# A change to a kernel

A Trainium2 kernel in raw Bass. Each change is traced through the code before it is run; then its result is given, and at the end why.

## The inputs

From the reference program:

~~~python
D_MODEL = 1024
BATCH = 1
SEQ = 512
DEPTH = 2
DEC_BATCH = 8
DEC_SEQ = 8
PAST_LEN = 1024
PAGE_SIZE = 128
D_A = D_MODEL // 2
CONV_W = 3
HD_B = 64
D_B = D_MODEL // 2
H_B = D_B // HD_B
R_W = 64
R_A = 64
R_G = 128
N_SHIFT = 3 * D_B + R_W + R_A + R_G
LNX_EPS = 64e-5
H_C = 4
DH_C = 64
Q_W = 2 * H_C * DH_C
K_W = 2 * H_C * DH_C
D_C = H_C * 2 * DH_C
SUBLN_EPS = 1e-5
Q_BLOCK = 128
N_IN = 3 * D_A + N_SHIFT + Q_W + K_W + D_C + 3 * D_MODEL
D_FF = 2816
NORM_EPS = 1e-6
kernel_name = 'hybrid_conv_rwkv7_diffattn_decoder_step'
~~~

The reference program's inputs, by name, type and shape:

~~~text
x_prompt: float32 [1, 512, 1024]
x_sample: float32 [8, 8, 1024]
cache_k: float32 [2, 80, 128, 8, 64]
cache_v: float32 [2, 80, 128, 4, 128]
state_wkv: float32 [2, 8, 8, 64, 64]
state_shift: float32 [2, 8, 1792]
state_conv: float32 [2, 8, 2, 512]
page_table: int32 [8, 8]
ffn1_norm: float32 [2, 1024]
ffn1_w_gate: float32 [2, 1024, 2816]
ffn1_w_up: float32 [2, 1024, 2816]
ffn1_w_down: float32 [2, 2816, 1024]
mix_norm: float32 [2, 1024]
w_in: float32 [2, 1024, 7936]
conv_w: float32 [2, 3, 512]
tm_mu: float32 [2, 1792]
w_up_w: float32 [2, 64, 512]
w0: float32 [2, 512]
a_up_w: float32 [2, 64, 512]
a0: float32 [2, 512]
g_up_w: float32 [2, 128, 512]
k_k: float32 [2, 512]
k_a: float32 [2, 512]
r_k: float32 [2, 8, 64]
lnx_w: float32 [2, 512]
lnx_b: float32 [2, 512]
lam_q1: float32 [2, 64]
lam_k1: float32 [2, 64]
lam_q2: float32 [2, 64]
lam_k2: float32 [2, 64]
subln_w: float32 [2, 128]
w_branch_a: float32 [2, 512, 1024]
w_branch_b: float32 [2, 512, 1024]
w_branch_c: float32 [2, 512, 1024]
w_out: float32 [2, 1024, 1024]
ffn2_norm: float32 [2, 1024]
ffn2_w_gate: float32 [2, 1024, 2816]
ffn2_w_up: float32 [2, 1024, 2816]
ffn2_w_down: float32 [2, 2816, 1024]
final_norm: float32 [1024]
~~~

## The kernel

This version passes the check below. Parts that the changes do not touch are left out, as marked.

~~~python
import math
from contextlib import ExitStack
import numpy as np
import concourse.bass as bass
from concourse import mybir
F32 = mybir.dt.float32
F32R = mybir.dt.float32r
I32 = mybir.dt.int32
ALU = mybir.AluOpType
ACT = mybir.ActivationFunctionType
AX = mybir.AxisListType
ds = bass.ds
P = 128
L = 2
D = 1024
KD = D // P
# ... lines 17 to 19 left out
ORDER = (0, 4, 1, 5, 2, 6, 3, 7)
TP, NB, TS = 512, 8, 8
NS = NB * TS
NT = TP + NS
NH = NT // 2
# ... lines 25 to 81 left out
    first = np.where(tt < TP, tt % W == 0, tt % TS == 0)
# ... lines 83 to 91 left out
class Steps:
    def __init__(self, sem, stage, book, new):
        self.sem, self.stage, self.book, self.new = sem, stage, book, new
        self.n, self.per, self.it, self.start = 0, 0, None, 0
        self.credit = book.get((stage, "per"), 0)
    def loop(self, it):
        if self.it is None:
# ... lines 99 to 105 left out
    def did(self, ins, name=None):
        ins.then_inc(self.sem, 1)
        self.n += 1
        if name is not None:
            assert self.new.get((self.stage, name), self.n) == self.n, (self.stage, name)
            self.new[(self.stage, name)] = self.n
    def own(self, eng):
        v = self.credit + self.n
        if self.it is not None:
# ... lines 115 to 118 left out
    def at(self, name):
        return self.credit + self.book.get((self.stage, name), 1)
    def wait(self, eng, name, it=0):
# ... lines 122 to 126 left out
class Weights:
    def __init__(self, core, steps, given):
        self.core = core
        self.A, self.V, self.Q = steps
# ... lines 131 to 134 left out
        self.freed = [None] * 5
# ... lines 136 to 138 left out
    def load(self, j, src):
        self.landed[j] += 1
        self.loads.append((j, src, self.freed[j]))
# ... lines 142 to 145 left out
    def plain(self, key, src):
# ... lines 147 to 149 left out
        self.freed[j] = f"lo{key}"
        self.block(key, self.core.raw_block[j][:, 0:src.shape[1], :], j, count)
    def send(self, sp, upto):
        core = self.core
        for n in range(self.sent, upto):
            j, src, free = self.loads[n]
            if n >= self.given:
                if free is not None:
# ... lines 158 to 160 left out
    def high(self, act):
# ... lines 162 to 166 left out
        if j is not None:
            act.wait_ge(self.core.block_in[j], count)
        if made is not None:
# ... lines 170 to 186 left out
class Sevens:
    def __init__(self, core, weights, steps, tag, before):
        self.core, self.weights, self.tag, self.before = core, weights, tag, before
        self.A, self.V, self.Q, self.G = steps
        self.at = {}
    def pair(self, p, parity, left, right, plain=False):
        w, raw = self.weights, self.core.raw_block
        j22 = 3 + parity
        n11 = w.load(0, left[:, 0:4, :])
        n22 = w.load(j22, right[:, 4:8, :])
        n12 = w.load(1, right[:, 0:4, :])
        n21 = w.load(2, left[:, 4:8, :])
        if plain:
            w.freed[0], w.freed[1], w.freed[2], w.freed[j22] = (f"lo{n}_{p}" for n in ("B11", "B12", "B21", "B22"))
        else:
            w.freed[0], w.freed[1], w.freed[2], w.freed[j22] = f"t1_{p}", f"loT1_{p}", f"t4_{p}", f"loB22_{p}"
        self.at[p] = (n11, n12, n21, n22, j22)
    def block(self, p, name):
        w, core = self.weights, self.core
        n11, n12, n21, n22, j22 = self.at[p]
        key = f"{name}_{p}"
        if name == "B11":
            w.block(key, core.raw_block[0][:], 0, n11)
        elif name == "B12":
            w.block(key, core.raw_block[1][:], 1, n12)
        elif name == "B21":
            w.block(key, core.raw_block[2][:], 2, n21)
        elif name == "B22":
            w.block(key, core.raw_block[j22][:], j22, n22)
        elif name == "T1":
            w.block(key, core.raw_block[1][:], made=f"t1_{p}")
# ... lines 218 to 221 left out
        else:
            w.block(key, core.t2[:], made=f"t4_{p}")
    def blocks(self, first, count):
        for p in range(first, first + count):
            self.block(p, "B11")
            if p > first:
                self.block(p - 1, "T4")
                self.block(p - 1, "B22")
            for name in ("B21", "T2", "T1", "T3"):
                self.block(p, name)
    def plain_blocks(self, p):
        for name in ("B11", "B12", "B21", "B22"):
# ... lines 234 to 237 left out
    def sums_t31(self, dve, p):
        core, V = self.core, self.V
        n11, n12, n21, n22, j22 = self.at[p]
        raw = core.raw_block
        dve.wait_ge(core.block_in[1], n12)
        dve.wait_ge(core.block_in[j22], n22)
        if self.before_it(p) is not None:
            dve.wait_ge(V.sem, V.at(f"loT3_{self.before_it(p)}"))
        V.did(dve.tensor_tensor(core.t3[:], raw[j22][:], raw[1][:], ALU.subtract), f"t3_{p}")
        dve.wait_ge(core.block_in[0], n11)
        V.did(dve.tensor_tensor(raw[1][:], raw[1][:], raw[0][:], ALU.subtract), f"t1_{p}")
    def sum_t2(self, dve, p):
        core, V = self.core, self.V
        j22 = self.at[p][4]
        if self.before_it(p) is not None:
            dve.wait_ge(V.sem, V.at(f"loT4_{self.before_it(p)}"))
        dve.wait_ge(V.sem, V.at(f"t1_{p}"))
        V.did(dve.tensor_tensor(core.t2[:], core.raw_block[1][:], core.raw_block[j22][:], ALU.subtract), f"t2_{p}")
    def open_pair(self, dve, p):
        self.sums_t31(dve, p)
        self.sum_t2(dve, p)
    def scalar_first(self, act):
        for _ in range(2):
            self.weights.high(act)
    def vector_first(self, dve):
        for _ in range(2):
            self.weights.low(dve)
    def sum_t4(self, dve, p):
        core, V = self.core, self.V
        dve.wait_ge(core.block_in[2], self.at[p][2])
        dve.wait_ge(V.sem, V.at(f"loT2_{p}"))
        V.did(dve.tensor_tensor(core.t2[:], core.t2[:], core.raw_block[2][:], ALU.add), f"t4_{p}")
    def left(self, name):
        core = self.core
        if name[0] == "A":
            c0, t = 4 * (name[2] == "2"), slice(NH * (name[1] == "2"), NH * (name[1] == "2") + NH)
# ... lines 274 to 276 left out
    def product(self, pe, p, name, left, out, start, ready=None):
        core = self.core
        pe.wait_ge(self.V.sem, self.V.at(f"lo{name}_{p}"))
        w_hi, w_lo = self.weights.pieces(f"{name}_{p}")
        operand = self.left(left)
        for c in range(4):
            if ready is not None:
# ... lines 284 to 289 left out
    def y(self, p):
        return self.core.E[1][:, p % 2, 0:NH]
    def x(self):
        return self.core.D[0][:, 0, 0:NH]
    def z(self):
        return self.core.D[0][:, 1, 0:NH]
    def p4(self, pe, p):
        pe.wait_ge(self.A.sem, self.A.at(f"u3_{p}"))
        self.product(pe, p, "T4", "A22", self.y(p), False)
    def p3(self, pe, p):
        pe.wait_ge(self.V.sem, self.V.at(f"c22_{p}"))
# ... lines 301 to 312 stand in the diff
            for c in range(4):
                if not given:
                    pe.wait_ge(V.sem, V.at(f"{tag}lo{c0 + c}"))
                for half in range(2):
                    t, o = slice(half * NH, half * NH + NH), out[:, half, 0:NH]
                    pe.matmul(o, w_hi[:, c, :], core.h_hi[:, c0 + c, t], start=(c0 + c == 0), stop=False)
                    pe.matmul(o, w_hi[:, c, :], core.h_lo[:, c0 + c, t], start=False, stop=False)
                    mm = pe.matmul(o, w_lo[:, c, :], core.h_hi[:, c0 + c, t], start=False, stop=(c0 + c == KD - 1))
            self.Q.did(mm, f"used{name}_{p}")
# ... lines 322 to 328 stand in the diff
            self.p4(pe, p - 1)
            self.p3(pe, p - 1)
            pe.wait_ge(V.sem, V.at(f"g1_{p - 1}"))
        else:
            pe.wait_ge(V.sem, V.at(before))
        self.product(pe, p, "B21", "A12", self.x(), True)
        pe.wait_ge(self.A.sem, self.A.at(f"s1_{p}"))
        self.product(pe, p, "T2", "S2", self.y(p), False,
                     (lambda c: pe.wait_ge(V.sem, V.at(f"{tag}slo{c}"))) if second else None)
# ... lines 338 to 342 left out
    def plain_act(self, act, carried, tables):
        core, tag, ahead = self.core, self.tag, lambda: self.weights.high(act)
        if not carried:
            ahead()
            vec = self.own_vec
            for q in range(4):
# ... lines 349 to 359 stand in the diff
        if carried:
            ahead()
    def plain_dve(self, dve, carried, gate, up, scaled):
        core, V, tag, p = self.core, self.V, self.tag, self.first
        ahead = lambda: self.weights.low(dve)
        two = lambda t: t.rearrange("p (b t) -> p b t", b=2)
# ... lines 366 to 389 stand in the diff
            act.wait_ge(self.V.sem, self.V.at(f"g1_{p - 1}"))
        self.A.did(act.activation(self.s1[:], self.y(p), ACT.Copy), f"s1_{p}")
    def copy_u2(self, act, p):
# ... lines 393 to 400 left out
    def c22(self, dve, p, out):
        dve.wait_ge(self.A.sem, self.A.at(f"u3_{p}"))
        dve.wait_ge(self.Q.sem, self.Q.at(f"usedT1_{p}"))
        self.V.did(dve.tensor_tensor(out, self.z(), self.u3[:], ALU.add), f"c22_{p}")
    def c12(self, dve, p, out):
        dve.wait_ge(self.A.sem, self.A.at(f"u2_{p}"))
        dve.wait_ge(self.Q.sem, self.Q.at(f"usedB22_{p}"))
        self.V.did(dve.tensor_tensor(out, self.z(), self.u2[:], ALU.add), f"c12_{p}")
    def g1(self, dve, p, out):
        dve.wait_ge(self.A.sem, self.A.at(f"s1_{p}"))
        dve.wait_ge(self.Q.sem, self.Q.at(f"usedB21_{p}"))
        self.V.did(dve.tensor_tensor(out, self.x(), self.s1[:], ALU.add), f"g1_{p}")
    def g2(self, dve, p, out):
        dve.wait_ge(self.Q.sem, self.Q.at(f"usedT4_{p}"))
        self.V.did(dve.tensor_tensor(out, self.y(p), self.core.rstd[:, NH:NT], ALU.mult), f"g2_{p}")
class FeedForward(Sevens):
    def __init__(self, core, l, which, weights, steps, first, tag, next_tag, before, next_vec, last=False, own_vec=None):
        super().__init__(core, weights, steps, tag, before)
        self.l, self.first, self.next_tag, self.next_vec, self.last = l, first, next_tag, next_vec, last
# ... lines 420 to 424 left out
        self.s1, self.u2, self.u3 = (tile(n, [P, NH]) for n in ("s1", "u2", "u3"))
        self.gate = [tile(f"gate{i}", [P, NT]) for i in range(2)]
        self.sil, self.up, self.prod = (tile(n, [P, NT]) for n in ("sil", "up", "prod"))
# ... lines 428 to 432 left out
        for h in range(2):
# ... lines 434 to 440 left out
            for j, c in enumerate(ORDER):
                for b, (lo, hi) in enumerate(self.parts):
                    weights.plain(self.down(h, j, b), wd[:, h * HF + lo:h * HF + hi, cols(c)])
                    if j == b == 0:
# ... lines 445 to 451 stand in the diff
        self.weights.send(sp, self.sends)
    def down_block(self, pe, h, j, b):
        out = self.core.D[1 - j % 2]
        lo, hi = self.parts[b]
        key = self.down(h, j, b)
        V = self.V
        if b == 0:
            if j >= 2:
                pe.wait_ge(V.sem, V.at(f"ev{self.tag}{h}_{j - 2}"))
            elif j == 1:
                pe.wait_ge(V.sem, V.at(f"c12_{self.first + h * HF + HF - 1}"))
            elif h == 1:
                pe.wait_ge(V.sem, V.at(f"ev{self.tag}0_{KD - 2}"))
        pe.wait_ge(V.sem, V.at(f"lo{key}"))
        w_hi, w_lo = self.weights.pieces(key)
        for c in range(lo, hi):
            if j == 0:
                pe.wait_ge(V.sem, V.at(f"{self.tag}a{h}_{c}"))
            for half in range(2):
                t, o = slice(half * NH, half * NH + NH), out[:, half, 0:NH]
# ... lines 472 to 475 left out
    def tensor(self, pe):
        core = self.core
        for h in range(2):
            p0 = self.first + h * HF
            for q in range(HF):
                if h == q == 0:
                    self.plain_pair(pe, p0, self.tag == "given")
                else:
                    self.turn(pe, p0 + q, f"ev{self.tag}0_{KD - 1}" if q == 0 else f"c12_{p0}" if (h, q) == (0, 1) else "pair")
# ... lines 485 to 490 left out
    def silu(self, act, p):
        act.wait_ge(self.V.sem, self.V.at(f"g2_{p}"))
        if p > self.first:
            act.wait_ge(self.V.sem, self.V.at(f"prod_{p - 1}"))
        self.A.did(act.activation(self.sil[:], self.gate[p % 2][:], ACT.Silu), f"silu_{p}")
# ... lines 496 to 499 left out
    def scalar(self, act, carried):
        core, ahead = self.core, lambda: self.weights.high(act)
        for h in range(2):
            p0 = self.first + h * HF
            for q in range(HF):
                p = p0 + q
                if h == q == 0:
                    self.plain_act(act, carried, "silu_and_others")
# ... lines 508 to 530 left out
            for j in range(KD):
                for b in range(3):
# ... lines 533 to 539 left out
                    if h == 1 and b == 2 and j >= 3 and j % 2 and not self.last:
                        core.sums_hi(act, j // 2 - 1, self.A, self.G, self.next_tag)
        ahead()
        self.end_act(act, KD - 1)
    def end_act(self, act, j):
        core, c = self.core, ORDER[j]
        act.wait_ge(self.V.sem, self.V.at(f"ev{self.tag}1_{j}"))
# ... lines 547 to 549 left out
    def times_up(self, dve, h, q):
# ... lines 551 to 555 left out
        self.V.did(dve.tensor_tensor(self.prod[:], self.up[:], self.sil[:], ALU.mult), f"prod_{p}")
# ... lines 557 to 561 left out
    def add_down(self, dve, h, j):
        core = self.core
        dve.wait_ge(self.Q.sem, self.Q.at(f"used{self.down(h, j, 2)}"))
        xs = core.x[:, ORDER[j], :].rearrange("p (b t) -> p b t", b=2)
        self.V.did(dve.scalar_tensor_tensor(xs, core.D[1 - j % 2][:, :, 0:NH], 0.5, xs, ALU.mult, ALU.add),
                   f"ev{self.tag}{h}_{j}")
    def vector(self, dve, carried, follow):
        core, V, ahead = self.core, self.V, lambda: self.weights.low(dve)
        r = core.rstd
        one, two = (slice(0, NH), slice(NH, NT))
        for h in range(2):
            p0 = self.first + h * HF
            for q in range(HF):
                p = p0 + q
                gate, last_gate = self.gate[p % 2], self.gate[1 - p % 2]
                if h == q == 0:
                    self.plain_dve(dve, carried, gate[:], self.up[:], False)
                    continue
                if q and p > self.first + 1:
                    self.sums_t31(dve, p)
                    ahead()
                    self.c22(dve, p - 1, self.up[:, two])
                    self.sum_t2(dve, p)
                    ahead()
                    self.g2(dve, p - 1, last_gate[:, two])
                    ahead()
# ... lines 588 to 593 stand in the diff
                ahead()
                dve.wait_ge(V.sem, V.at(f"g1_{p}"))
                V.did(dve.tensor_tensor(gate[:, one], gate[:, one], r[:, one], ALU.mult), f"g1r_{p}")
                ahead()
# ... lines 598 to 603 left out
            self.c22(dve, p, self.up[:, two])
            ahead()
            self.g2(dve, p, self.gate[p % 2][:, two])
            ahead()
            self.c12(dve, p, self.up[:, one])
            for j in range(KD):
                for b in range(3):
# ... lines 611 to 614 left out
                    if (j, b) == (KD - 1, 2) and h == 0:
                        self.open_pair(dve, p + 1)
# ... lines 617 to 622 left out
                    if h == 1 and j and b == 2:
                        core.tail_acc(dve, j - 1, self.A, V, self.next_tag)
                        if j >= 3 and j % 2 and not self.last:
                            core.sums_lo(dve, j // 2 - 1, self.A, V, self.next_tag)
# ... lines 627 to 633 left out
    def pool(self, pool, carried):
        core = self.core
        if not carried:
            for q in range(4):
                core.sums(pool, q, self.A, self.G, self.tag)
        for p in range(self.first, self.first + 2 * HF):
# ... lines 640 to 642 left out
            self.G.did(pool.tensor_tensor(self.sil[:], self.sil[:], core.rstd[:], ALU.mult), f"gr_{p}")
# ... lines 644 to 646 left out
class Project(Sevens):
    def __init__(self, core, l, runs, dest, weights, steps, first, tag, before, spills):
        super().__init__(core, weights, steps, tag, before)
        self.l, self.first, self.dest, self.spills, self.next_tag = l, first, dest, spills, None
        tile = core.region(f"project{l}", core.r0)
        self.s1, self.u2, self.u3 = (tile(n, [P, NH]) for n in ("s1", "u2", "u3"))
# ... lines 653 to 655 left out
        for q in range(self.pairs):
            left, right = (win[:, :, c * P:(c + 1) * P] for c in tiles[2 * q:2 * q + 2])
            self.pair(first + q, q % 2, left, right, q == 0)
# ... lines 659 to 661 left out
        self.block(first + self.pairs - 1, "B22")
        self.sends = len(weights.loads)
    def sync(self, sp):
        core, V = self.core, self.V
# ... lines 666 to 670 left out
        sp.wait_ge(V.sem, V.at(f"loB22_{last}"))
        sp.wait_ge(V.sem, V.at(f"loT1_{last}"))
# ... lines 673 to 683 left out
    def scalar(self, act, carried):
        ahead = lambda: self.weights.high(act)
        self.plain_act(act, carried, None)
# ... lines 687 to 702 left out
    def tile(self, p, s):
        return self.dest[:, 2 * (p - self.first) + s, :]
    def vector(self, dve, carried, follow):
        V, ahead = self.V, lambda: self.weights.low(dve)
        r = self.core.rstd
        one, two = (slice(0, NH), slice(NH, NT))
        def scale(p, s, t):
            out = self.tile(p, s)[:, t]
            V.did(dve.tensor_tensor(out, out, r[:, t], ALU.mult))
        self.plain_dve(dve, carried, self.tile(self.first, 0), self.tile(self.first, 1), True)
        for p in range(self.first + 1, self.first + self.pairs):
            later = p > self.first + 1
            if later:
                self.sums_t31(dve, p)
                ahead()
                self.c22(dve, p - 1, self.tile(p - 1, 1)[:, two])
                self.sum_t2(dve, p)
                ahead()
                self.g2(dve, p - 1, self.tile(p - 1, 0)[:, two])
                ahead()
# ... lines 723 to 728 stand in the diff
            ahead()
            dve.wait_ge(V.sem, V.at(f"g1_{p}"))
            scale(p, 0, one)
            ahead()
# ... lines 733 to 736 left out
        self.c22(dve, p, self.tile(p, 1)[:, two])
        self.g2(dve, p, self.tile(p, 0)[:, two])
# ... lines 739 to 741 left out
    def pool(self, pool, carried):
        pass
class Merge:
    def __init__(self, core, l, y, y_hi, y_lo, m_hi, m_lo, tile, weights, steps, next_tag, next_vec):
        self.core, self.l, self.weights = core, l, weights
        self.y, self.y_hi, self.y_lo, self.m_hi, self.m_lo = y, y_hi, y_lo, m_hi, m_lo
        self.A, self.V, self.Q, self.G = steps
        self.gates = [tile(f"gate{i}", [P, 3, NT]) for i in range(3)]
# ... lines 750 to 755 left out
        for n in range(self.branches):
            weights.plain(f"br{n}", wb[n % 3][:, :, n // 3 * P:(n // 3 + 1) * P])
            self.sends.append(len(weights.loads))
        for j, c in enumerate(ORDER):
# ... lines 760 to 766 stand in the diff
        for n in range(self.branches):
            self.weights.send(sp, self.sends[n])
            for c in {2: (0,), 3: (1, 2)}.get(n, ()):
                self.gates_for(sp, c)
# ... lines 771 to 773 left out
    def products(self, pe, key, hi, lo, out, first, last, ready):
        pe.wait_ge(self.V.sem, self.V.at(f"lo{key}"))
        w_hi, w_lo = self.weights.pieces(key)
        for c in range(4):
            if ready is not None:
                ready(c)
            for half in range(2):
                t, o = slice(half * NH, half * NH + NH), out[:, half, 0:NH]
                pe.matmul(o, w_hi[:, c, :], hi[:, c, t], start=(first and c == 0), stop=False)
                pe.matmul(o, w_hi[:, c, :], lo[:, c, t], start=False, stop=False)
                mm = pe.matmul(o, w_lo[:, c, :], hi[:, c, t], start=False, stop=(last and c == 3))
        self.Q.did(mm, f"used{key}")
    def tensor(self, pe):
        core, V = self.core, self.V
        for n in range(self.branches):
# ... lines 789 to 801 stand in the diff
        ahead = lambda: self.weights.high(act)
        def open_gates(c):
            act.wait_ge(core.gates_in[c % 3], 16 * (c // 3) + 16)
            A.did(act.activation(self.gates[c % 3][:], self.gates[c % 3][:], ACT.Sigmoid), f"open{c}")
        open_gates(0)
        for n in range(self.branches):
            ahead()
            if n % 3 == 2:
                c = n // 3
                act.wait_ge(V.sem, V.at(f"acc{c}"))
                A.did(act.activation(self.m_hi[:, c, :], self.acc[:], ACT.Copy), f"mhi{c}")
# ... lines 813 to 816 left out
        for j in range(KD):
            for b in range(2):
# ... lines 819 to 821 left out
                if b == 1 and j >= 3 and j % 2:
                    core.sums_hi(act, j // 2 - 1, A, self.G, self.next_tag)
        ahead()
        self.end_act(act, KD - 1)
    def end_act(self, act, j):
        core, c = self.core, ORDER[j]
        act.wait_ge(self.V.sem, self.V.at(f"evm{j}"))
# ... lines 829 to 831 left out
        core = self.core
        rows = core.gates_d.rearrange("p (b c) t -> p b c t", b=3)
        act.dma_start(self.gates[c % 3][:], rows[:, :, c, :]).then_inc(core.gates_in[c % 3], 16)
    def scalar_first(self, act):
        for _ in range(2):
            self.weights.high(act)
        for i in range(CB):
            if i == 0:
                act.wait_ge(self.core.late, 48 * (self.l + 1))
            self.A.did(act.activation(self.y_hi[1][:, i, :], self.y[:, CB + i, :], ACT.Copy), f"yhi{CB + i}")
        act.preload_act_table_set("sigmoid_and_others")
    def rest_y(self, dve, b, i):
        if b == 1:
            dve.wait_ge(self.A.sem, self.A.at(f"yhi{CB + i}"))
        self.V.did(dve.tensor_tensor(self.y_lo[b][:, i, :], self.y[:, b * CB + i, :], self.y_hi[b][:, i, :].bitcast(F32),
# ... lines 847 to 854 left out
                self.rest_y(dve, b, i)
    def vector(self, dve, carried, follow):
        core, A, V, Q = self.core, self.A, self.V, self.Q
        two = lambda t: t.rearrange("p (a t) -> p a t", a=2)
# ... lines 859 to 865 stand in the diff
                if c:
                    dve.wait_ge(V.sem, V.at(f"mlo{c - 1}"))
                V.did(dve.tensor_tensor(two(self.acc[:]), out, two(self.gates[c % 3][:, b, :]), ALU.mult), f"evb{n}")
                return
            if b == 2:
                dve.wait_ge(V.sem, V.at(f"ab{c}"))
            V.did(dve.tensor_tensor(two(self.part[:]), out, two(self.gates[c % 3][:, b, :]), ALU.mult), f"evb{n}")
            dve.wait_ge(V.sem, V.at(f"evb{n}"))
            V.did(dve.tensor_tensor(self.acc[:], self.acc[:], self.part[:], ALU.add), f"ab{c}" if b == 1 else f"acc{c}")
        def rest(n):
            c, b = divmod(n, 3)
            if b == 2:
                dve.wait_ge(A.sem, A.at(f"mhi{c}"))
                V.did(dve.tensor_tensor(self.m_lo[c // 4][:, c % 4, :], self.acc[:], self.m_hi[:, c, :].bitcast(F32), ALU.subtract),
                      f"mlo{c}")
        def add_out(j):
            dve.wait_ge(Q.sem, Q.at(f"usedout{j}_1"))
# ... lines 883 to 889 stand in the diff
            ahead()
            if n:
                rest(n - 1)
        for j in range(KD):
            for b in range(2):
# ... lines 895 to 902 left out
                elif j:
                    core.tail_acc(dve, j - 1, A, V, self.next_tag)
                    if j >= 3 and j % 2:
                        core.sums_lo(dve, j // 2 - 1, A, V, self.next_tag)
# ... lines 907 to 910 left out
    def pool(self, pool, carried):
        for q in range(4):
            self.core.sums(pool, q, self.A, self.G, self.next_tag)
class Core:
    def __init__(self, nc, ctx, io, book):
# ... lines 916 to 925 left out
        self.pe_steps, self.act_steps = sem("pe_steps"), sem("act_steps")
        self.dve_steps, self.pool_steps = sem("dve_steps"), sem("pool_steps")
# ... lines 928 to 944 left out
        at = BASE
# ... lines 946 to 959 left out
        self.rstd = fixed("norm_rstd", [P, NT])
        assert at <= BASE + 5120
        at = BASE + 5120
# ... lines 963 to 975 left out
        s_bytes = 4 * 4 * 4 * NH
# ... lines 977 to 982 left out
        self.s_hi = self.place("s_hi", [P, 4, 4, NH], self.s_at, F32R)
        self.s_lo = self.place("s_lo", [P, 4, 4, NH], self.s_at + s_bytes, F32R)
        self.s_raw = self.place("s_raw", [P, 4, 4, NH], self.s_at + s_bytes)
# ... lines 986 to 989 left out
        self.D = [ctx.enter_context(nc.psum_tensor(f"dense{s}", [P, 2, 512], F32)) for s in range(2)]
        self.E = [ctx.enter_context(nc.psum_tensor(f"extra{s}", [P, 2, 512], F32)) for s in range(2)]
# ... lines 992 to 995 left out
        def tile(name, shape, dt=F32):
            t = self.place(f"{prefix}_{name}", shape, here[0], dt)
            here[0] += (4 * int(np.prod(shape[1:])) + 31) // 32 * 32
            assert here[0] <= LIMIT, (prefix, name, here[0])
            return t
        tile.at = here
# ... lines 1002 to 1015 left out
        for i, (sem, n) in enumerate(sems):
# ... lines 1017 to 1028 left out
    def products(self, pe, k, s, hi, lo, out, bank_use=None, first=True, last=True, ready=None):
        pe.wait_ge(self.w_split, 2 * k + s + 3)
        if bank_use is not None:
            pe.wait_ge(self.evac[bank_use[0]], bank_use[1])
        chunks = hi.shape[1]
        for c in range(chunks):
            if ready is not None:
                ready(c)
            w_hi, w_lo = self.whi[s][:, c, :], self.wlo[s][:, c, :]
            for half in range(2):
                t = slice(half * NH, (half + 1) * NH)
                o = out[:, half, 0:NH]
                pe.matmul(o, w_hi, hi[:, c, t], start=(first and c == 0), stop=False)
                pe.matmul(o, w_hi, lo[:, c, t], start=False, stop=False)
                mm = pe.matmul(o, w_lo, hi[:, c, t], start=False, stop=(last and c == chunks - 1))
        mm.then_inc(self.mm_done, 1)
# ... lines 1045 to 1057 left out
    def fill_products(self, pe, units):
        for k in range(units):
# ... lines 1060 to 1062 left out
            for c in range(KD):
                w_hi, w_lo = self.whi[k % 2][:, c, :], self.wlo[k % 2][:, c, :]
                for half in range(2):
                    t = slice(half * NH, (half + 1) * NH)
                    o = self.D[1][:, half, 0:NH]
# ... lines 1068 to 1073 left out
    def fill_out(self, dve, k, stage):
# ... lines 1075 to 1077 left out
        two = lambda t: t.rearrange("p (a t) -> p a t", a=2)
        dve.tensor_tensor(two(stage[k % 2][:]), self.D[1][:, :, 0:NH], two(self.rstd[:]), ALU.mult).then_inc(self.f_out, 1)
# ... lines 1080 to 1082 left out
    def fill_queue(self, sp, l, first, units, stage, late=False):
# ... lines 1084 to 1093 left out
    def chase(eng, split, segments):
        k0 = 0
        for n, (pairs, unroll, finish, enter, *written) in enumerate(segments):
# ... lines 1097 to 1104 left out
            if enter is not None:
# ... lines 1106 to 1119 left out
    def sums(self, pool, q, A, G, tag):
        s = lambda i: self.s_raw[:, i, q, :]
        pool.wait_ge(A.sem, A.at(f"{tag}part{q + 4}"))
        G.did(pool.tensor_tensor(s(3), s(2), s(3), ALU.add), f"{tag}s1{q}")
# ... lines 1124 to 1128 left out
        G.did(pool.tensor_tensor(s(1), s(1), s(0), ALU.add), f"{tag}s4{q}")
    def sums_hi(self, act, q, A, G, tag):
        act.wait_ge(G.sem, G.at(f"{tag}s4{q}"))
        A.did(act.activation(self.s_hi[:, :, q, :], self.s_raw[:, :, q, :], ACT.Copy), f"{tag}shi{q}")
    def sums_lo(self, dve, q, A, V, tag):
        dve.wait_ge(A.sem, A.at(f"{tag}shi{q}"))
        V.did(dve.tensor_tensor(self.s_lo[:, :, q, :], self.s_raw[:, :, q, :], self.s_hi[:, :, q, :].bitcast(F32), ALU.subtract), f"{tag}slo{q}")
    def tail_act(self, act, j, c, A, V, tag, vec, plain=False):
# ... lines 1137 to 1149 left out
    def tail_acc(self, dve, j, A, V, tag):
        dve.wait_ge(A.sem, A.at(f"{tag}sq{j}"))
        dve.wait_ge(V.sem, V.at(f"{tag}acc{j - 1}" if j else f"{tag}zero"))
        V.did(dve.tensor_tensor(self.acc[:], self.acc[:], self.sq[:], ALU.add), f"{tag}acc{j}")
    def stat_pe(self, pe, tag, V, Q):
        if tag != "given":
            pe.wait_ge(V.sem, V.at(f"{tag}acc{KD - 1}"))
        for half in range(2):
            mm = pe.matmul(self.E[0][:, half, 0:NH], self.ones[:], self.acc[:, half * NH:(half + 1) * NH],
                           start=True, stop=True)
        Q.did(mm, f"{tag}stat")
    def stat_act(self, act, tag, A, Q):
        act.preload_act_table_set("sqrt_and_others")
        act.wait_ge(Q.sem, Q.at(f"{tag}stat"))
        A.did(act.activation(self.rstd[:].rearrange("p (a t) -> p a t", a=2), self.E[0][:, :, 0:NH], ACT.Sqrt,
                             bias=self.eps[:, 0:1], scale=1.0 / D), f"{tag}root")
    def stat_dve(self, dve, tag, next_tag, A, V, Q, half):
        dve.wait_ge(A.sem, A.at(f"{tag}root"))
        r = self.rstd[:, half * NH:(half + 1) * NH]
        V.did(dve.reciprocal(r, r), f"{tag}rstd{half}")
        if half == 0 and next_tag is not None:
# ... lines 1171 to 1201 left out
    def setup(self):
        nc, io, ev = self.nc, self.io, self.evac
# ... lines 1204 to 1209 left out
        A, V, Q, G = self.stage_steps("setup")
# ... lines 1211 to 1215 left out
        def first_weights(sp):
            left, right = (rows_of(n)[:, 0:KD, 0:P] for n in ("ffn1_w_gate", "ffn1_w_up"))
            sp.dma_start(self.raw_block[0][:], left[:, 0:4, :]).then_inc(self.w_loaded[0], 16)
            sp.dma_start(self.raw_block[3][:], right[:, 4:8, :]).then_inc(self.w_loaded[1], 16)
            sp.dma_start(self.raw_block[1][:], right[:, 0:4, :]).then_inc(self.w_loaded[0], 16)
            sp.dma_start(self.raw_block[2][:], left[:, 4:8, :]).then_inc(self.w_loaded[1], 16)
# ... lines 1222 to 1225 left out
        with nc.Block() as block:
# ... lines 1227 to 1251 left out
            def _(pe):
                def turn(c):
                    if c >= 2:
                        A.wait(pe, f"x{c - 2}")
                        V.wait(pe, f"xs{c - 2}")
# ... lines 1257 to 1276 left out
            def _(act):
# ... lines 1278 to 1289 left out
                for c in range(KD):
                    V.wait(act, f"xs{c}")
# ... lines 1292 to 1299 left out
            def _(dve):
                V.did(dve.memset(self.acc[:], 0.0), "hzero")
                def copy(c):
                    Q.wait(dve, f"x{c}")
                    V.did(dve.tensor_copy(self.x[:, c, TP:NT], self.D[c % 2][:, 1, 0:NS]), f"xs{c}")
                copy(0)
                copy(1)
                for c in range(KD):
# ... lines 1308 to 1311 left out
                    if c == KD - 3:
# ... lines 1313 to 1317 left out
                        V.did(dve.tensor_reduce(lsum[:], lprod[:].rearrange("a i (l d) -> a (i l) d", l=L), AX.X, ALU.add), "dots")
# ... lines 1319 to 1335 left out
        at = [a for lo, hi in ((12, 24), (32, 36))
              for a in range(self.r0 + lo * KB, self.r0 + hi * KB - 4 * DB + 1, 4 * DB)]
        assert len(at) >= 2 * NPG
        return at
    def prompt_attention(self, l, proj, y, vtok, tile):
        nc, io = self.nc, self.io
        A, V, Q, G = self.stage_steps("prompt")
# ... lines 1343 to 1347 left out
        S = [tile(f"S{i}", [P, 2, TP]) for i in range(2)]
# ... lines 1349 to 1392 left out
        with nc.Block() as block:
            @block.sync
            def _(sp):
# ... lines 1396 to 1399 left out
                for eng, led, t, out in ((None, A, ktok, "k"), (None, V, vtok, "v")):
                    w = 0 if t is ktok else 1
# ... lines 1402 to 1428 left out
            def _(pe):
# ... lines 1430 to 1447 left out
                for t in range(HC // 2):
# ... lines 1449 to 1460 left out
                    for u in range(NU):
                        g, i = divmod(u, TP // P)
                        if u + 2 < NU:
                            Vt.wait(pe, f"scaled{u}", t)
# ... lines 1465 to 1467 left out
                        if t * NU + u == 2 * NU - 1:
                            Gt.wait(pe, "conv1", t)
                            Vt.wait(pe, f"scaled{u - 1}", t)
# ... lines 1471 to 1524 left out
            def _(dve):
# ... lines 1526 to 1529 left out
                for t in range(HC // 2):
                    Vt.loop(t)
                    def maxima(u):
# ... lines 1533 to 1540 left out
                        Vt.did(dve.scalar_tensor_tensor(s[:, :, 0:n], self.E[u % 2][:, :, 0:n], 0.125, bias,
                                                        ALU.mult, ALU.add), f"scaled{u}")
# ... lines 1543 to 1547 left out
                    for u in range(NU):
# ... lines 1549 to 1559 left out
                        Vt.did(dve.scalar_tensor_tensor(s[:, 0, 0:n], s[:, 1, 0:n], r[:, 1:2], s[:, 0, 0:n],
                                                           ALU.mult, ALU.add), f"attn{u}")
# ... lines 1562 to 1564 left out
                        if ends_at(t * NU + u) is not None:
# ... lines 1566 to 1568 left out
            def _(pool):
# ... lines 1570 to 1579 left out
                for h in range(HC):
# ... lines 1581 to 1591 left out
                    xs = lambda j: flat(j, slice(TP, NT)).rearrange("p (b s) -> p b s", b=NB)
# ... lines 1593 to 1599 left out
                    Gt.did(pool.tensor_tensor(ext_s[:, :, 2:], xs(8), xs(0), ALU.mult))
                    Gt.own(pool)
                    ty, tys = tmp[:, 0:TP], tmp[:, TP:NT].rearrange("p (b s) -> p b s", b=NB)
                    for j in range(3):
# ... lines 1604 to 1610 left out
                        if j:
                            Gt.own(pool)
                            Gt.did(pool.tensor_tensor(tmp[:], tmp[:], tmp2[:], ALU.add))
# ... lines 1614 to 1624 left out
    def sample_attention(self, l, proj, y, vtok, tile):
        nc, io = self.nc, self.io
        A, V, Q, G = self.stage_steps("sample")
# ... lines 1628 to 1630 left out
        S = tile("S", [P, PAST + NS])
# ... lines 1632 to 1635 left out
        at = tile("at", [P, (NPG + 1) * HC * TS])
# ... lines 1637 to 1639 left out
        sq, rstd = norm("sq", [P, TP]), norm("rstd", [P, TP])
# ... lines 1641 to 1651 left out
        with nc.Block() as block:
# ... lines 1653 to 1692 left out
            def _(pe):
# ... lines 1694 to 1706 left out
                def scores(b):
# ... lines 1708 to 1710 left out
                    if b and head_at(b - 1) is not None:
# ... lines 1712 to 1727 left out
                for b in range(NB):
# ... lines 1729 to 1732 left out
                    if h is not None:
# ... lines 1734 to 1758 left out
            def _(act):
# ... lines 1760 to 1777 left out
                for b in range(NB):
# ... lines 1779 to 1788 left out
                    if h is not None:
# ... lines 1790 to 1793 left out
                        A.did(act.activation(rstd[:], self.D[1][:, 0, :], ACT.Ln, bias=self.eps[:, 1:2], scale=1.0 / P), f"log{h}")
# ... lines 1795 to 1801 left out
                    if h is not None:
                        A.did(act.activation(rstd[:], rstd[:], ACT.Exp, scale=-0.5), f"rstd{h}")
                    if head_at(b + 1) is not None:
# ... lines 1805 to 1819 left out
            def _(dve):
# ... lines 1821 to 1829 left out
                V.did(dve.scalar_tensor_tensor(e0[:], comb[:, 1, :], self.nlam[:], comb[:, 0, :], ALU.mult, ALU.add))
                for b in range(NB):
                    Q.wait(dve, f"scores{b}")
                    dve.scalar_tensor_tensor(S[:, 0:PAST].rearrange("p (a k) -> p a k", a=2), self.D[0][:], 0.125,
                                             past[:].rearrange("p (a k) -> p a k", a=2), ALU.mult, ALU.add)
                    V.own(dve)
                    V.did(dve.scalar_tensor_tensor(S[:, PAST:], self.D[1][:, 0, 0:NS], 0.125, new[:, b, :],
                                                   ALU.mult, ALU.add), f"scaled{b}")
# ... lines 1838 to 1855 left out
                    if h is not None:
                        yh = y[:, 8 + h, 0:TP]
                        A.wait(dve, f"rstd{h}")
                        V.did(dve.tensor_tensor(rstd[:], rstd[:], yh, ALU.mult))
                        V.own(dve)
                        V.did(dve.tensor_scalar(yh, rstd[:], self.vec[:, sw:sw + 1], self.one_li[:], ALU.mult, ALU.mult),
# ... lines 1862 to 1867 left out
    def project_shifted(self, l, z, last, tile):
        nc, io, ev = self.nc, self.io, self.evac
        A, V, Q, G = self.stage_steps("z")
# ... lines 1871 to 1874 left out
        with nc.Block() as block:
# ... lines 1876 to 1892 left out
            def _(pe):
                self.products(pe, 0, 0, self.h_hi, self.h_lo, self.D[0], (0, 1))
# ... lines 1895 to 1899 left out
                self.products(pe, 0, 1, self.h_hi, self.h_lo, self.D[1], (1, 1))
                with pe.Fori(0, pairs - 1) as k:
                    for s in range(2):
                        self.products(pe, k + 1, s, self.h_hi, self.h_lo, self.D[s], (s, k + 2))
# ... lines 1904 to 1909 left out
            def _(dve):
                def shift(k, j, _, s):
# ... lines 1912 to 1916 left out
                    dve.tensor_tensor(z[:, ds(c, 1), :].rearrange("p a (b t) -> p (a b) t", b=2), self.D[s][:, :, 0:NH],
                                      self.rstd[:].rearrange("p (b t) -> p b t", b=2), ALU.mult).then_inc(ev[s], 1)
                    dve.wait_ge(ev[s], k + 2)
# ... lines 1920 to 1930 left out
                    dve.scalar_tensor_tensor(zc, d[:], self.vec[:, ds(c + mu0, 1)], zc, ALU.mult, ALU.add)\
# ... lines 1932 to 1934 left out
    def recurrence(self, l, z, y, y_hi, y_lo, last, rows_out, tile):
        nc, io = self.nc, self.io
        A, V, Q, G = self.stage_steps("rwkv")
        At, Vt, Qt, Gt = self.stage_steps("rwkv", True)
        E, D = self.E, self.D
# ... lines 1940 to 1960 left out
        S = [tile(f"S{i}", [P, W]) for i in range(2)]
        SP, Xs, Us, so, carried = (tile(n, [P, W]) for n in ("SP", "Xs", "Us", "so", "carried"))
        omka = tile("omka", [P, CB])
        stage = [tile(f"stage{i}", [P, NT]) for i in range(2)]
        first, fills, per = FILL_PROMPT, 3 * KD - FILL_PROMPT, (3 * KD - FILL_PROMPT) // CB
# ... lines 1966 to 1969 left out
        two = lambda t: t.rearrange("p (a t) -> p a t", a=2)
# ... lines 1971 to 1984 left out
        with nc.Block() as block:
# ... lines 1986 to 2006 left out
            def _(pe):
# ... lines 2008 to 2015 left out
                for p in range(CB):
# ... lines 2017 to 2084 left out
                    for w in range(NW - 1):
# ... lines 2086 to 2094 left out
                        At.wait(pe, f"xs{w}", p)
# ... lines 2096 to 2124 left out
                    At.wait(pe, f"xs{w}", p)
# ... lines 2126 to 2159 left out
            def _(act):
# ... lines 2161 to 2180 left out
                for p in range(CB):
# ... lines 2182 to 2201 left out
                    Vt.wait(act, "before", p)
# ... lines 2203 to 2308 left out
                    Vt.did(dve.tensor_tensor(lw[:], cum[:], lw[:], ALU.subtract), "before")
# ... lines 2310 to 2451 left out
    def finish(self):
        nc, io = self.nc, self.io
        tile = self.region("final", self.r0)
        A, V, Q, G = self.stage_steps("final")
# ... lines 2456 to 2458 left out
        with nc.Block() as block:
# ... lines 2460 to 2475 left out
            def _(act):
# ... lines 2477 to 2481 left out
                V.wait(act, "rstd")
# ... lines 2483 to 2509 left out
    def build(self):
# ... lines 2511 to 2517 left out
        m_hi = self.place("m_hi", [P, KD, NT], self.r0, F32R)
        spot = lambda name, at: self.place(name, [P, CB, NT], self.r0 + at * KB, F32R)
        m_lo = [spot("m_lo_a", 8), spot("m_lo_b", 26)]
        y_hi = [spot("y_hi_a", 12), spot("y_hi_b", 30), spot("y_hi_c", 20)]
        y_lo = [spot("y_lo_a", 16), spot("y_lo_b", 34), spot("y_lo_c", 38)]
# ... lines 2523 to 2544 left out
        for l in range(L):
# ... lines 2546 to 2550 left out
            after = tile.at[0]
# ... lines 2552 to 2564 left out
    for _ in range(2):
# ... lines 2566 to 2584 left out
def kernel(**inputs):
# ... lines 2586 to 2589 left out
    def io_of(nc):
        io = {n: nc.dram_tensor(f"in_{n}_dram", a.shape, mybir.dt.from_np(a.dtype), kind="ExternalInput").ap()
              for n, a in arrays.items()}
        io.update({n: nc.dram_tensor(f"out_{n}_dram", shape, F32, kind="ExternalOutput").ap() for n, shape in _OUTS})
# ... lines 2594 to 2597 left out
~~~

## The check

Each version is built for the chip and then run in the instruction-level simulator with its race detector on. The run must end, and the outputs must be finite and agree with the reference within bounds. A version can fail by a data race, a semaphore race, a deadlock, NaN or inf, wrong values, a read of memory that it has not written, or a refusal by the build. The simulator fills memory that was never written with NaN and refuses most reads of bytes that still belong to an earlier tile. The race detector takes semaphore waits and drains, with what follows from them, as order. Queue order serves between TensorE's matmuls and transposes, except in the row-tile case below; on another engine it does not order a compute instruction's write after an earlier compute instruction's read, whatever the distance. It also counts as data races, when nothing orders them, two engines on one PSUM bank and 32-partition quadrant, reads included; two matmuls from different row tiles of one tiling mode into one bank and quadrant; and two Pool instructions in which different Q7 cores both read or both write the same 16 partitions, the cores being counted from each operand's start partition. A wait on an engine's compute instruction covers its earlier compute instructions. Most reads of SBUF or PSUM bytes last written under another tensor's name are refused, padding included.

## Change 1, to the kernel above

~~~diff
--- before.py
+++ after.py
@@ -301,12 +301,12 @@
         self.product(pe, p, "B22", "S4", self.z(), False)
     def plain_pair(self, pe, p, given):
         core, V, tag = self.core, self.V, self.tag
-        E, D = core.E[1], core.D[0]
-        banks = ((E, "B11", 0), (D, "B12", 0), (E, "B21", 4), (D, "B22", 4))
+        left, right = core.D[1], core.D[0]
+        banks = ((left, "B11", 0), (right, "B12", 0), (left, "B21", 4), (right, "B22", 4))
         for n, (out, name, c0) in enumerate(banks):
-            if name == "B12" and self.before is not None:
-                pe.wait_ge(V.sem, V.at(self.before))
-            if name == "B21":
+            if n < 2 and self.before is not None:
+                pe.wait_ge(V.sem, V.at(self.before[n]))
+            if n == 2:
                 core.stat_pe(pe, tag, V, self.Q)
             pe.wait_ge(V.sem, V.at(f"lo{name}_{p}"))
             w_hi, w_lo = self.weights.pieces(f"{name}_{p}")
@@ -322,7 +322,8 @@
     def turn(self, pe, p, before):
         V, tag = self.V, self.tag
         second = p == self.first + 1
-        pe.wait_ge(V.sem, V.at(f"g2_{p - 1 if second else p - 2}"))
+        if not second:
+            pe.wait_ge(V.sem, V.at(f"g2_{p - 2}"))
         self.product(pe, p, "B11", "A11", self.y(p), True)
         first = before != "pair"
         if not first:
@@ -349,11 +350,13 @@
                 core.part(act, q, self.A, tag, vec)
                 core.part(act, q + 4, self.A, tag, vec)
         ahead()
+        if not carried:
+            core.sums_hi(act, 0, self.A, self.G, tag)
         core.stat_act(act, tag, self.A, self.Q)
         if tables is not None:
             act.preload_act_table_set(tables)
         ahead()
-        for q in range(3 if carried else 0, 4):
+        for q in range(3 if carried else 1, 4):
             if q == 2:
                 ahead()
             core.sums_hi(act, q, self.A, self.G, tag)
@@ -366,24 +369,24 @@
         if not carried:
             ahead()
         ahead()
+        self.open_pair(dve, p + 1)
         core.stat_dve(dve, tag, self.next_tag, self.A, V, self.Q, 0)
         core.stat_dve(dve, tag, None, self.A, V, self.Q, 1)
         ahead()
-        self.open_pair(dve, p + 1)
-        dve.wait_ge(self.Q.sem, self.Q.at(f"usedB21_{p}"))
+        dve.wait_ge(self.Q.sem, self.Q.at(f"usedB22_{p}"))
         dve.wait_ge(V.sem, V.at(f"{tag}rstd1"))
-        V.did(dve.tensor_tensor(two(gate), core.E[1][:, :, 0:NH], two(core.rstd[:]), ALU.mult), f"g2_{p}")
-        for q in range(3 if carried else 0, 4):
-            if q == 2:
-                ahead()
-            core.sums_lo(dve, q, self.A, V, tag)
-        if carried:
-            ahead()
-        dve.wait_ge(self.Q.sem, self.Q.at(f"usedB22_{p}"))
         if scaled:
             V.did(dve.tensor_tensor(two(up), core.D[0][:, :, 0:NH], two(core.rstd[:]), ALU.mult), f"c12_{p}")
         else:
             V.did(dve.tensor_copy(two(up), core.D[0][:, :, 0:NH]), f"c12_{p}")
+        ahead()
+        core.sums_lo(dve, 3 if carried else 0, self.A, V, tag)
+    def plain_rest(self, dve, carried, gate):
+        core, p = self.core, self.first
+        two = lambda t: t.rearrange("p (b t) -> p b t", b=2)
+        for q in range(4 if carried else 1, 4):
+            core.sums_lo(dve, q, self.A, self.V, self.tag)
+        self.V.did(dve.tensor_tensor(two(gate), core.D[1][:, :, 0:NH], two(core.rstd[:]), ALU.mult), f"g2_{p}")
     def copy_s1(self, act, p):
         act.wait_ge(self.Q.sem, self.Q.at(f"usedB11_{p}"))
         if p > self.first + 1:
@@ -445,7 +448,7 @@
                         self.block(p0 + HF - 1, "T4")
                         self.block(p0 + HF - 1, "B22")
         self.sends = len(weights.loads)
-        self.after = f"ev{tag}1_{KD - 1}"
+        self.after = (f"ev{tag}1_{KD - 2}", f"ev{tag}1_{KD - 1}")
     def down(self, h, j, b):
         return f"{self.tag}d{h}_{j}_{b}"
     def sync(self, sp):
@@ -588,6 +591,8 @@
                     self.c12(dve, p - 1, self.up[:, one])
                 else:
                     ahead()
+                    if q and not h:
+                        self.plain_rest(dve, carried, last_gate[:])
                 self.sum_t4(dve, p)
                 ahead()
                 self.g1(dve, p, gate[:, one])
@@ -723,6 +728,7 @@
                 self.c12(dve, p - 1, self.tile(p - 1, 1)[:, one])
             else:
                 ahead()
+                self.plain_rest(dve, carried, self.tile(self.first, 0))
             self.sum_t4(dve, p)
             ahead()
             self.g1(dve, p, self.tile(p, 0)[:, one])
@@ -760,7 +766,7 @@
             for b in range(2):
                 weights.plain(f"out{j}_{b}", wo[:, 4 * b:4 * b + 4, c * P:(c + 1) * P])
         self.sends.append(len(weights.loads))
-        self.after = f"evm{KD - 2}"
+        self.after = (f"evm{KD - 2}", f"evm{KD - 1}")
         self.tag = "merge"
     def sync(self, sp):
         core, V = self.core, self.V
@@ -789,13 +795,13 @@
             b = n % 3
             if n >= 2:
                 pe.wait_ge(V.sem, V.at(f"evb{n - 2}"))
-            self.products(pe, f"br{n}", self.y_hi[b], self.y_lo[b], core.D[n % 2], True, True,
+            self.products(pe, f"br{n}", self.y_hi[b], self.y_lo[b], core.D[1 - n % 2], True, True,
                           (lambda i, b=b: pe.wait_ge(V.sem, V.at(f"ylo{b * CB + i}"))) if n in (1, 2) else None)
         for j in range(KD):
             pe.wait_ge(V.sem, V.at(f"evb{self.branches - 2 + j}" if j < 2 else f"evm{j - 2}"))
             for b in range(2):
                 r = slice(4 * b, 4 * b + 4)
-                self.products(pe, f"out{j}_{b}", self.m_hi[:, r, :], self.m_lo[b], core.D[j % 2], b == 0, b == 1,
+                self.products(pe, f"out{j}_{b}", self.m_hi[:, r, :], self.m_lo[b], core.D[1 - j % 2], b == 0, b == 1,
                               (lambda i, b=b: pe.wait_ge(V.sem, V.at(f"mlo{4 * b + i}"))) if j == 0 else None)
     def scalar(self, act, carried):
         core, A, V = self.core, self.A, self.V
@@ -859,7 +865,7 @@
         ahead = lambda: self.weights.low(dve)
         def gated(n):
             c, b = divmod(n, 3)
-            out = core.D[n % 2][:, :, 0:NH]
+            out = core.D[1 - n % 2][:, :, 0:NH]
             dve.wait_ge(Q.sem, Q.at(f"usedbr{n}"))
             if b == 0:
                 dve.wait_ge(A.sem, A.at(f"open{c}"))
@@ -883,7 +889,7 @@
             if j == 0:
                 dve.wait_ge(core.spilled, 16)
             xs = two(core.x[:, ORDER[j], :])
-            V.did(dve.tensor_tensor(xs, core.D[j % 2][:, :, 0:NH], xs, ALU.add), f"evm{j}")
+            V.did(dve.tensor_tensor(xs, core.D[1 - j % 2][:, :, 0:NH], xs, ALU.add), f"evm{j}")
         for n in range(self.branches):
             if n:
                 gated(n - 1)
~~~

### Trace

1. Hunks in order.
 - `plain_pair`: the left output moves from `E[1]` to `D[1]`; `before` becomes a pair of names, one waited at n=0 and one at n=1.
 - `turn`: the wait on `g2_{p-1}` is dropped for the second pair.
 - `plain_act`: `sums_hi` 0 moves ahead of `stat_act`.
 - `plain_dve`: `open_pair(p + 1)` moves ahead of both `stat_dve` calls and of one `ahead()`; `c12` comes earlier; `g2` and most `sums_lo` move to the new `plain_rest`.
 - FeedForward `after`: a pair, `ev..1_6` and `ev..1_7`.
 - Two `vector` methods: `plain_rest` is called after the `ahead()` of the second pair.
 - Merge: `after` is a pair (`evm6`, `evm7`), and `D[n % 2]`, `D[j % 2]` become `D[1 - ...]` in the writers and in the readers.

2. Do the two `before` names guard the right banks? In FeedForward, `out = self.core.D[1 - j % 2]`: j=6 uses `D[1]`, j=7 uses `D[0]`. `before[0]` = `ev..1_6` precedes the left product in `D[1]`, and `before[1]` = `ev..1_7` precedes the right product in `D[0]`. In Merge, j=6 is now `D[1]` with `evm6`, and j=7 is `D[0]` with `evm7`. Both match.

3. Merge swap: branch n writes `D[1 - n % 2]` after `evb{n-2}`, and `gated(n)` reads the same index. With 3·8 = 24 branches, n=23 uses `D[0]` and n=22 uses `D[1]`. Output j=0 writes `D[1]` after `evb22`, and j=1 writes `D[0]` after `evb23`. Closed by `pe.wait_ge(V.sem, V.at(f"evb{self.branches - 2 + j}" ...))`.

4. The dropped `g2` wait: the second turn starts `B11` in `self.y(p)`, an `E[1]` bank. The plain pair no longer writes or reads `E[1]`, and the statistic uses `E[0]`. The earlier readers of `E[1]` are DVE work of an older stage, which the `lo` and `before` waits on `V.sem` postdate. The third turn still waits `g2_{first}`. The next writer of `D[1]` in FeedForward is `down_block` with h=0, j=0. By then PE has passed that third-turn wait, since HF = 22/2 = 11 pairs run first. `D[0]` is guarded by `c12_{p0}` before `B21`. Nothing fails here.

5. DVE order around `open_pair`, by counting weight blocks. The block order is B11, B12, B21, B22 for the plain pair p, then for p+1 B11, B21, T2, T1, T3, then B11 of p+2, and so on. In the not-carried case `vector_first` makes 2 lows and `plain_dve` begins with two more, so all four plain blocks are lowered. The passing code then ran both `stat_dve`, a fifth `ahead()`, which is `loB11_{p+1}`, and only then `open_pair(p + 1)`. A sixth (`B21`) came in the `sums_lo` loop, and the seventh (`T2`) in the `else: ahead()` of the second pair. `sum_t4` then waits `loT2_{p+1}`, which the seventh has supplied, so the count holds together. The carried form has one `ahead()` fewer inside `plain_dve` both before and after the change, which fits an entry with three already lowered.

6. The new order is: four lows, `open_pair(p + 1)`, two `stat_dve`, fifth low. The total number of `ahead()` calls is unchanged (4 not carried, 3 carried), so the later block sequence is intact. What moved is that `t3_{p+1}`, `t1_{p+1}` and `t2_{p+1}` are now issued before `loB11_{p+1}`.

7. Does anything rely on `loB11` preceding `t1`? In `Sevens.pair` a non-plain pair sets `w.freed[0] ... = f"t1_{p}", ...`. So the next load into `raw_block[0]` is released by `t1` alone. `t1` is `V.did(dve.tensor_tensor(raw[1][:], raw[1][:], raw[0][:], ALU.subtract), f"t1_{p}")`, one reader of `raw[0]`. The other is block B11: `w.block(key, core.raw_block[0][:], 0, n11)`, whose high piece is made on ACT and low piece on DVE from that buffer. With `t1` after `loB11`, a V count reaching `t1` covers that low read. With `t1` before it, the count says nothing about it.

8. The steady state agrees. At the top of a later pair comes `sums_t31(p)`, then one `ahead()`, then `sum_t2(p)`, which waits `loT4_{p-1}` on its own engine. In the block order `T4_{p-1}` directly follows `B11_p`. So `T4_{p-1}` is lowered at that one `ahead()` at the latest, and `B11_p` was lowered before `t1_p`. The release name was built on this order, and h=1's `open_pair` is the only other opening.

9. Follow real trips for the FeedForward with first = p. Loads 0..3 are pair p and loads 4..7 are pair p+1: buffers 0, j22, 1, 2. Load 8 is pair p+2's left half into `raw_block[0]`, carrying `self.freed[0]` = `t1_{p+1}`. `send` goes in order, with `free` from the list. The waits of loads 4..7 name plain lows of pair p or older work, none later than `loB22_p`. After `t1_{p+1}` completes, SP can therefore start load 8.

10. Meanwhile DVE does `t2_{p+1}`, then `stat_dve`, which waits `{tag}root`. That needs the ones-matmul and the ACT square root. Only then comes `loB11_{p+1}`, reading `raw_block[0]`. On no printed wait does load 8 follow that read, or the high copy of the same block on ACT. Does the wait for the landed count help? It orders the read after load 4, not before load 8. The body of `send` at the wait is left out, but the list gives it one name, `t1_{p+1}`. Load 8 writes bytes that `loB11_{p+1}` may still be reading: an unordered write against a read, and with a late root the low piece would come from pair p+2's weights.

11. Remaining buffers: `raw_block[1]` is freed by `loT1`, and `raw_block[2]` by `t4`, which follows `loB21` (the sixth low) since `sum_t4` follows the seventh. j22 is freed by `loB22`. Those stay sound. Only buffer 0 lost its cover.

12. Deadlock check on the move: `open_pair` waits loads 4..7, whose release lows are already issued on DVE; `root` depends on PE and ACT, not on `open_pair`. `T2` of the second turn waits `slo{c}` per chunk, and `plain_rest` supplies 1..3 (3 already before it if carried) straight after `loT2`. The ACT `sums_hi` 0 waits only on Pool sums. No cycle appears.

13. `plain_rest` operands: `last_gate` at q=1 is `gate[first % 2]`, the plain pair's gate, and `usedB21` is covered by the earlier wait on the later `usedB22`. `rstd1` was waited on before `c12`. Sound.

14. Weighing: banks, names and counts close; `raw_block[0]` does not. The missing order exists in the first FeedForward on every schedule, whether or not the load is quick enough to damage values, so the race detector should report it ahead of any value comparison. Forecast: a data race between the DMA reload of `raw_block[0]` and the B11 split of the second pair.

Verdict before the run: it fails with a data race (chance of passing: 6 in 100).

### Result

The version failed with a data race.

~~~text
RaceCondition: Single-core race (core 0)
READ(block11_69) without proper synchronization with prior op WRITE(block11_69) that updates block_in0 to 48, but this READ only waited on block_in0 >= 32. The prior op is SDMA packets on HWDGE queue of SP (qSPDynamicHW) engines 0,1,2,3,4,5,6,7,8,9,10,11,12,13,14,15 (#32 on engine 0).
Prior Instruction I-532 :  SP DMACopy wait:S[dve_steps]>=6 out=[dt.float32@block11_69_set:[[512, 128], [128, 4], [1, 128]]] in=[dt.float32@in_ffn1_w_gate_dram_set+256:[[2816, 128], [360448, 4], [1, 128]]] queue=qSPDynamicHW mode=Copy oob_is_err=True cce_op=AluOpType.bypass single_packet=False ant_dge_precooked=True  update:S[block_in0]+=16
Current Instruction I-5424 : ACT Activation wait:S[pe_steps]>=2 out=[dt.float32r@slot_hi1_75_set:[[512, 128], [1, 512]]] in=[dt.float32@block11_69_set:[[512, 128], [1, 512]], 0, 1, 0] func=ActivationFunctionType.Copy  update:S[act_steps]++1
~~~

## Trying a fix

Steps 7 to 10 found this. SP's I-532, released at `dve_steps` 6 (four lows, t3, t1), takes `block_in0` to 48. ACT's I-5424, the high copy waiting for 32, reads `block11_69`. The second pair's buffer 0 needs release by `loB11`.

~~~diff
--- before.py
+++ after.py
@@ -200,5 +200,6 @@
             w.freed[0], w.freed[1], w.freed[2], w.freed[j22] = (f"lo{n}_{p}" for n in ("B11", "B12", "B21", "B22"))
         else:
-            w.freed[0], w.freed[1], w.freed[2], w.freed[j22] = f"t1_{p}", f"loT1_{p}", f"t4_{p}", f"loB22_{p}"
+            left_done = f"loB11_{p}" if p == self.first + 1 else f"t1_{p}"
+            w.freed[0], w.freed[1], w.freed[2], w.freed[j22] = left_done, f"loT1_{p}", f"t4_{p}", f"loB22_{p}"
         self.at[p] = (n11, n12, n21, n22, j22)
     def block(self, p, name):
~~~

For the second pair `loB11` follows `t1` on DVE and, as in plain pairs, should cover the ACT high copy too, so its count releases every reader of buffer 0. FeedForward and Project both set `self.first` before pairing. Later pairs keep `t1`. The low depends on loads already issued and on the root, not on load 8, so no cycle is seen. Counts and space stay. The chief risk is a second race that the first hid, in left-out lines. Chance of passing: 85 in 100.

The patched version passed the check.

The pass confirms in the simulator that releasing the second pair's buffer 0 by `loB11` removes the race and that no second fault was hidden; the patched version was not run on a chip. The patch cures the fault and keeps the early `open_pair`. It gives up the overlap of load 8 with the wait for the root. That `loB11` also covers the ACT high copy rests on left-out lines. Putting `open_pair` back behind the fifth low would restore the same order, but it would take back that part of the change.

## Why change 1 failed

A write over a buffer has to be ordered after every earlier reader of it; this comes from the code and the message. Before the change `loB11_{p+1}` preceded `t1_{p+1}` on DVE, so the release name `t1` covered both.

A chip could be harmed (not run): the Trainium skill's DMA page says any wait sits on the issuing sequencer, so after it nothing holds the data back, and pair p+1 could use pair p+2's weights.

The trace in hindsight. Steps 7 to 10 decided it and hold. Two details are inexact, and neither changes the forecast. Step 12 has `open_pair` wait for loads 4..7, but `sums_t31` and `sum_t2` wait only for 4..6; load 7, in `raw_block[2]`, is waited for in `sum_t4`. Step 4 calls the earlier readers of `E[1]` DVE work, but `copy_s1` on ACT reads `self.y(p)` too; `g1` on DVE waits for that copy. The message names the ACT high copy, which step 10 mentions beside the DVE low. The patched version keeps the bank swaps, the pair of `before` names, the dropped `g2` wait and `plain_rest`, and its pass settles those doubts for the simulator. Step 10 rested in part on the left-out body of `send`, and step 5 guessed the carried entry at three lows.

To carry over. When a change moves an instruction whose step count serves as a buffer's release, or moves a reader of that buffer, list every reader on every engine and check that each still precedes the named step or is ordered before the overwrite in another way.
